# A change to a kernel

A Trainium2 kernel in raw Bass. Each change is traced through the code before it is run; then its result is given, and at the end why.

## The inputs

From the reference program:

~~~python
D_MODEL = 1024
BATCH = 1
SEQ = 1024
DEPTH = 1
CTX_LEN = 256
GRID_W = 64
N_MOD = 6
EPS = 1e-6
GLA_HEADS = 4
GLA_DK = 64
GLA_DV = 128
GLA_LR = 16
GLA_TAU = 16.0
GLA_CHUNK = 64
ML_HEADS = 4
ML_DH = 128
ML_CHUNK = 64
CONV_K = 3
N_GROUPS = 4
EXP_PER_GROUP = 8
N_EXPERTS = N_GROUPS * EXP_PER_GROUP
TOP_K = 2
D_EXPERT = 512
MOE_BLOCK = 128
GLA_QK_W = GLA_HEADS * GLA_DK
GLA_V_W = GLA_HEADS * GLA_DV
ML_W = ML_HEADS * ML_DH
MIX_W = GLA_V_W + ML_W
IN_SPLITS = (GLA_QK_W, GLA_QK_W, GLA_V_W, GLA_V_W, 2 * GLA_LR, 2 * ML_W, ML_W, ML_W, 2 * ML_HEADS, 2 * ML_HEADS)
IN_W = sum(IN_SPLITS)
MIX_WIDTH = 512
N_BRANCH = 4
MLA_HEADS = 8
QK_NOPE = 64
QK_ROPE = 32
V_HEAD = 64
Q_LORA = 384
KV_LORA = 256
ROPE_THETA = 10000.0
Q_BLOCK = 128
POOL_WINDOWS = (2, 4, 8, 16)
POOL_GROUP = MIX_WIDTH // 4
SSD_HEADS = 8
SSD_HEADDIM = 64
SSD_GROUPS = 2
SSD_STATE = 64
SSD_CHUNK = 128
CONV_WIDTH = 4
SSD_XBC = SSD_HEADS * SSD_HEADDIM + 2 * SSD_GROUPS * SSD_STATE
LRU_BLOCKS = 8
def setup_inputs(seed=0):
    out = dict(first_inputs(seed))
    for name, value in second_inputs(seed + 1).items():
        if name != "x":
            out[name + "_2"] = value
    return out
def setup_inputs(seed=0):
    import zlib
    import numpy as np
    out = dict(_drawn_inputs(seed))
    spreads = {}
    factors = {'ml_conv_b': 8.0,
     'ml_i_b': 8.0,
     'ml_norm_g': 3.014,
     'router_group_b': 3.49,
     'router_expert_b': 4.253,
     'q_norm_2': 8.0,
     'kv_norm_2': 8.0,
     'ssd_conv_b_2': 48.168,
     'ssd_d_2': 39.336,
     'lru_conv_b_2': 12.986,
     'lru_b_a_2': 200.0,
     'lru_b_i_2': 64.0,
     'g_ple_2': 200.0,
     'pool_scale_2': 5.961,
     'ssd_dt_bias_2': 64.0,
     'ssd_a_log_2': 8.0,
     'ssd_norm_2': 8.0,
     'lru_w_a_2': 2.925,
     'g_mlp_2': 3.628}
    for name, (base, spread) in spreads.items():
        noise = np.random.default_rng([zlib.crc32(name.encode()), seed]).standard_normal(out[name].shape)
        drawn = base * np.exp(spread * noise) if base else spread * noise
        out[name] = __import__('jax').numpy.asarray(drawn.astype(out[name].dtype))
    for name, factor in factors.items():
        out[name] = (out[name] * factor).astype(out[name].dtype)
    return out
~~~

## The kernel

This version passes the check below. Parts that the changes do not touch are left out, as marked.

~~~python
import math
from contextlib import ExitStack
import numpy as np
import concourse.bass as bass
from concourse import mybir
F32 = mybir.dt.float32
I32 = mybir.dt.int32
F32R = mybir.dt.float32r
U32 = mybir.dt.uint32
ALU = mybir.AluOpType
ACT = mybir.ActivationFunctionType
AX = mybir.AxisListType
P = 128
D = 1024
KD = D // P
SEQ, CTX = 1024, 256
TOT = CTX + SEQ
EPS = 1e-6
CH = 128
NCC, NCX = CTX // CH, SEQ // CH
NCH = NCC + NCX
GRID_W = 64
NEG = -1e30
BANK = 512
NE, NG, EG, DE = 32, 4, 8, 512
SLOT = 128
NBLK = SEQ * 2 // SLOT + NE
class Stage:
    def __init__(self, nc, name):
        self.nc, self.name, self.stack, self.used = nc, name, ExitStack(), []
# ... lines 31 to 37 left out
    def sb(self, name, shape, dt=F32):
        return self.stack.enter_context(self.nc.sbuf_tensor(f"{self.name}_{name}", shape, dt))
    def ps(self, name, shape=(P, BANK)):
        return self.stack.enter_context(self.nc.psum_tensor(f"{self.name}_{name}", list(shape), F32))
    def sem(self, name):
        self.used.append(self.nc.alloc_semaphore(f"{self.name}_{name}"))
        return self.used[-1]
    def sems(self, name, n):
        return [self.sem(f"{name}{i}") for i in range(n)]
class Steps:
    def __init__(self, eng, sem, n=0):
        self.eng, self.sem, self.n = eng, sem, n
    def then(self, ins):
        ins.then_inc(self.sem, 1)
        self.n = self.n + 1
        self.eng.wait_ge(self.sem, self.n)
# ... lines 54 to 64 left out
def product3(nc, out, w, x, first, last):
    nc.tensor.matmul(out, w[0], x[0], start=first, stop=False)
    nc.tensor.matmul(out, w[0], x[1], start=False, stop=False)
    return nc.tensor.matmul(out, w[1], x[0], start=False, stop=last)
def split(nc, name, t, high, rest, n):
    with Stage(nc, name) as s:
        rounded, left = s.sem("rounded"), s.sem("left")
# ... lines 72 to 85 left out
        self.raw = [s.sb(f"raw{j}", [P, size]) for j in range(2)]
        self.high = [s.sb(f"high{j}", [P, size], F32R) for j in range(2)]
        self.one, self.filled = s.sb("one", [P, 1]), s.sem("filled")
        self.low = [s.sb(f"low{j}", [P, size], F32R) for j in range(2)]
        self.w_in, self.rounded, self.split, self.used = s.sems("w_in", 2), s.sem("rounded"), s.sems("split", 2), s.sems("used", 2)
# ... lines 91 to 116 left out
        summed, out_taken, stored, x_in = s.sems("summed", 2), s.sems("taken", 2), s.sems("stored", 2), s.sems("x_in", 2)
# ... lines 118 to 169 left out
def gemm_tokens(nc, name, w, groups, width, h, hl, t0, nt, out_dram, beside=None):
    total, half = groups * nt, KD * width // 2
    conv, tiles_ = beside or (None, [])
    turn = {(x + 1) * total // len(tiles_) - 1: n for x, n in enumerate(tiles_)}
    with Stage(nc, name) as s:
        raw = s.sb("raw", [P, KD * width])
        wh = [s.sb(f"h{g}", [P, KD * width], F32R) for g in range(groups)]
        wl = [s.sb(f"l{g}", [P, KD * width], F32R) for g in range(groups)]
        ob = [s.sb(f"o{b}", [P, width]) for b in range(4)]
        ps = [s.ps(f"p{b}") for b in range(4)]
        w_in, summed, taken, stored = s.sems("w_in", 2), s.sem("summed"), s.sem("taken"), s.sems("stored", 4)
        rounded, parted = s.sem("rounded"), s.sem("parted")
        cut = [slice(x * half, (x + 1) * half) for x in range(2)]
# ... lines 183 to 220 left out
                def high(g):
                    for x in range(2):
                        act.wait_ge(w_in[x], g * 16 + 16)
                        nc.scalar.activation(wh[g][:, cut[x]], raw[:, cut[x]], ACT.Copy).then_inc(rounded, 1)
# ... lines 225 to 247 left out
        w_in, summed, out_taken = s.sems("w_in", unroll), s.sems("summed", unroll), s.sems("taken", unroll)
        stored, x_in = s.sems("stored", unroll), s.sems("x_in", unroll)
# ... lines 250 to 305 left out
        squared, used, summed = s.sem("squared"), s.sem("used"), s.sem("summed")
# ... lines 307 to 351 left out
        squared, used, inverted = s.sem("squared"), s.sem("used"), s.sem("inverted")
        meant, rooted, scaled, gained, left = s.sem("meant"), s.sem("rooted"), s.sem("scaled"), s.sem("gained"), s.sem("left")
# ... lines 354 to 405 left out
        ps, pt = [s.ps(f"p{j}") for j in range(3)], s.ps("pt")
        c_in, silu, w_in, used, taken = s.sem("c_in"), s.sem("silu"), s.sems("w_in", 3), s.sems("used", 3), s.sems("taken", 3)
        turned, own = s.sem("turned"), s.sem("own")
# ... lines 409 to 434 left out
                    mm = nc.tensor.transpose(pt[:, 2 * n:2 * n + 2], rows[:, n * P:(n + 1) * P], C["ident"][0:2, 0:2])
# ... lines 436 to 452 left out
        hh, hl = s.sb("hh", [P, KD, TOT], F32R), s.sb("hl", [P, KD, TOT], F32R)
# ... lines 454 to 472 left out
        half = conv.TILES // 2
        gemm_tokens(nc, "z3", A["w_in_v"], 2, 512, hh, hl, 0, NCH, R["z_v"], beside=(conv, range(0, half)))
        gemm_tokens(nc, "z4", A["w_in_g"], 2, 512, hh, hl, CTX, NCX, R["z_g"], beside=(conv, range(half, 2 * half)))
class GridConv:
    TILES, ROWS = 8, SEQ // GRID_W
    def __init__(self, nc, s, A, R):
        self.nc, self.A, self.R = nc, A, R
# ... lines 480 to 482 left out
        self.raw = [s.sb(f"raw{j}", [P, TOT]) for j in range(2)]
        self.out = [s.sb(f"out{j}", [P, TOT]) for j in range(2)]
        self.consts, self.x_in, self.zeroed, self.taken = s.sem("consts"), s.sems("x_in", 2), s.sem("zeroed"), s.sems("taken", 2)
        self.summed, self.gated, self.done, self.stored, self.own = (
            s.sems("summed", 2), s.sems("gated", 2), s.sems("done", 2), s.sems("stored", 2), s.sem("own"))
# ... lines 488 to 502 left out
        V, j, rows = self.nc.vector, n % 2, self.ROWS
        st = Steps(dve, self.own, self.steps)
        pad, padc, raw, out = self.pad[j], self.padc[j], self.raw[j], self.out[j]
# ... lines 506 to 523 left out
    def gate(self, act, n):
        j = n % 2
        act.wait_ge(self.summed[j], n // 2 + 1)
        self.nc.scalar.activation(self.out[j][:], self.out[j][:], ACT.Silu, bias=self.b[:, n:n + 1]).then_inc(self.gated[j], 1)
        act.wait_ge(self.done[j], n // 2 + 1)
        act.dma_start(self.R["mqk"][n], self.out[j][:]).then_inc(self.stored[j], 16)
        if n >= self.TILES - 2:
            act.wait_ge(self.stored[j], self.TILES // 2 * 16)
# ... lines 532 to 535 left out
        lr, up = s.sb("lr", [P, TOT]), s.sb("up", [P, 2, P])
        upb = s.sb("upb", [P, 4])
        room = room.rearrange("p a b -> p (a b)")
        raw = room[:, 0:4 * TOT].rearrange("p (n t) -> p n t", t=TOT)
# ... lines 540 to 544 left out
        got, summed, exped, own, zeroed = s.sem("got"), s.sem("summed"), s.sem("exped"), s.sem("own"), s.sem("zeroed")
# ... lines 546 to 631 left out
        cut, att_done, kt_done, masked, kt_taken, mid_done, o_done, stepped, o_taken, own = (
            s.sem(x) for x in ("cut", "att_done", "kt_done", "masked", "kt_taken", "mid_done", "o_done", "stepped", "o_taken", "own"))
# ... lines 634 to 680 left out
                        mm = nc.tensor.transpose(pk[:, q * CH:(q + 1) * CH], cur[:, q // 2, q % 2, 2, :], C["ident"][:])
# ... lines 682 to 709 left out
def mlstm_gates(nc, A, R, negm, cols, C):
    R64 = 64
    with Stage(nc, "mg") as s:
# ... lines 713 to 715 left out
        zeroed, got, exped, rows, turned, own = (s.sem(x) for x in ("zeroed", "got", "exped", "rows", "turned", "own"))
# ... lines 717 to 774 left out
                        mm = nc.tensor.transpose(ps[b][:, j * R64:(j + 1) * R64], (ig, t)[a][:, c * CH:(c + 1) * CH], C["ident"][0:R64, 0:R64])
                    mm.then_inc(turned, 1)
MS_CTX, MS_LAT = 6, 13
def mlstm_scan(nc, A, R, negm, cols, v, out, C):
# ... lines 779 to 801 left out
    with Stage(nc, "ms") as s:
# ... lines 803 to 805 left out
        got, start = s.sem("got"), s.sem("start")
        with nc.Block() as block:
# ... lines 808 to 813 left out
            def _(act):
                act.wait_ge(got, 48)
                def cut(w, n, c, i):
# ... lines 817 to 826 left out
            def _(dve):
# ... lines 828 to 836 left out
                def args(w, n, c, i):
                    st = own(w, n, i, 0)
                    last = CH - 1 if w.d == 0 else 0
# ... lines 840 to 847 left out
                        st.then(V.tensor_tensor(w.arg[:], w.arg[:], C["cut"][:, w.d].unsqueeze(1).broadcast_to([P, H, CH]), ALU.min))
# ... lines 849 to 881 left out
            def _(pe):
# ... lines 883 to 886 left out
                def first(w, n, c, i):
# ... lines 888 to 893 left out
                        mm = nc.tensor.transpose(w.pk[:, h * CH:(h + 1) * CH], w.kcur[:, h, :], C["ident"][:])
# ... lines 895 to 899 left out
                def second(w, n, c, i):
# ... lines 901 to 919 left out
def mixer_norm(nc, A, R, out, mixT, C):
    H = 8
    with Stage(nc, "mn") as s:
        gate = s.sb("gate", [P, NCX, 2 * 512])
        sq, y = [s.sb(f"sq{j}", [P, D]) for j in range(4)], [s.sb(f"y{j}", [P, D]) for j in range(2)]
        ss, gn = s.sb("ss", [P, NCX, H]), s.sb("gn", [P, KD])
        pt = [[s.ps(f"pt{j}{x}") for x in range(2)] for j in range(2)]
        got, added, squared, reduced, meant, rooted, inverted, gated = (
            s.sem(x) for x in ("got", "added", "squared", "reduced", "meant", "rooted", "inverted", "gated"))
        normed, y_done, turned, moved = s.sems("normed", 2), s.sems("y_done", 2), s.sems("turned", 2), s.sems("moved", 2)
        flat = lambda x: x.rearrange("p a n -> p (a n)")
        heads = lambda x: x.rearrange("p (h e) -> p h e", h=H)
        with nc.Block() as block:
# ... lines 933 to 964 left out
            def _(act):
                S = nc.scalar
                with act.Fori(0, NCX // 4) as i:
                    for j in range(4):
# ... lines 969 to 971 left out
                        S.activation(sq[j][:], flat(out[:, 0, bass.ds(c, 1), :]), ACT.Square).then_inc(squared, 1)
                act.wait_ge(meant, 1)
                S.activation(ss[:], ss[:], ACT.Sqrt).then_inc(rooted, 1)
                act.wait_ge(got, 48)
                S.activation(gate[:, :, 0:512], gate[:, :, 0:512], ACT.Silu).then_inc(gated, 1)
                S.activation(gate[:, :, 512:1024], gate[:, :, 512:1024], ACT.Sigmoid).then_inc(gated, 1)
                with act.Fori(0, NCX // 2) as i:
                    for j in range(2):
                        act.wait_ge(turned[j], i + 1)
# ... lines 981 to 984 left out
            def _(pe):
                with pe.Fori(0, NCX // 2) as i:
                    for j in range(2):
# ... lines 988 to 990 left out
                            mm = nc.tensor.transpose(pt[j][n // 4][:, n % 4 * CH:(n % 4 + 1) * CH], y[j][:, n * CH:(n + 1) * CH], C["ident"][:])
                        mm.then_inc(turned[j], 1)
def add_scaled(nc, gain):
    return lambda ns, out, ps, n, a, m, side: nc.vector.scalar_tensor_tensor(out, ps, gain(n), side, ALU.mult, ALU.add)
def router_logits(nc, A, R, h, L, C):
    with Stage(nc, "rl") as s:
        w, b = s.sb("w", [P, KD, NG + NE]), s.sb("b", [P, NG + NE])
        row = [s.sb(f"row{j}", [P, D]) for j in range(2)]
        pl, pt = [s.ps(f"pl{j}") for j in range(2)], [[s.ps(f"pt{j}{x}") for x in range(2)] for j in range(2)]
        got, logits, biased, turned, moved, stored = s.sem("got"), s.sem("logits"), s.sem("biased"), s.sem("turned"), s.sem("moved"), s.sems("stored", 2)
        with nc.Block() as block:
            @block.sync
            def _(sp):
                sp.dma_start(w[:], A["router_w"]).then_inc(got, 16)
                sp.dma_start(b[:], A["router_b"].broadcast_to([P, NG + NE])).then_inc(got, 16)
                for c in range(NCX):
                    sp.wait_ge(moved, 2 * c + 2)
                    sp.dma_start(R["h2rows"][c * P:(c + 1) * P, :], row[c % 2][:]).then_inc(stored[c % 2], 16)
                for j in range(2):
                    sp.wait_ge(stored[j], 16 * NCX // 2)
            @block.tensor
            def _(pe):
                pe.wait_ge(got, 32)
                for c in range(NCX):
# ... lines 1015 to 1022 left out
                        mm = nc.tensor.transpose(pt[c % 2][k // 4][:, k % 4 * P:(k % 4 + 1) * P], h[:, k, c * P:(c + 1) * P], C["ident"][:])
                    mm.then_inc(turned, 1)
            @block.vector
            def _(dve):
                dve.wait_ge(got, 32)
                for c in range(NCX):
                    dve.wait_ge(logits, c + 1)
                    nc.vector.tensor_tensor(L[:, c, :], pl[c % 2][:, 0:NG + NE], b[:], ALU.add).then_inc(biased, 1)
            @block.scalar
            def _(act):
                for c in range(NCX):
                    act.wait_ge(turned, c + 1)
                    if c >= 2:
                        act.wait_ge(stored[c % 2], 16 * (c // 2))
                    for x in range(2):
                        nc.scalar.activation(row[c % 2][:, x * BANK:(x + 1) * BANK], pt[c % 2][x][:], ACT.Copy).then_inc(moved, 1)
def route(nc, A, R, L, dest, wt, owner, pairs, C):
    with Stage(nc, "rt") as s:
        oh, ohn = s.sb("oh", [P, NCX, NG]), s.sb("ohn", [P, NCX, NG])
        t8, gm, gs = s.sb("t8", [P, NCX]), s.sb("gm", [P, NCX]), s.sb("gs", [P, NCX])
        em, top, topi, topf = s.sb("em", [P, NCX, NE]), s.sb("top", [P, NCX, 8]), s.sb("topi", [P, NCX, 8], U32), s.sb("topf", [P, NCX, 2])
        hot, both, base = s.sb("hot", [P, NCX, 2, NE]), s.sb("both", [P, NCX, NE]), s.sb("base", [P, NCX, NE])
        cnt, nb, cum, one = s.sb("cnt", [P, NE]), s.sb("nb", [P, NE]), s.sb("cum", [P, NE]), s.sb("one", [P, NE])
# ... lines 1046 to 1052 stand in the diff
        with nc.Block() as block:
# ... lines 1054 to 1060 stand in the diff
            def _(pool):
                nc.gpsimd.memset(zero[:], 0).then_inc(noted, 1)
                nc.gpsimd.iota(tok[:], pattern=[[P, NCX], [0, 16]], base=0, channel_multiplier=1).then_inc(noted, 1)
                pool.wait_ge(noted, 2)
                pool.wait_ge(placed, 1)
                pool.wait_ge(filled, 16)
                for c in range(NCX):
                    for k in range(2):
                        nc.gpsimd.indirect_dma_start(out=R["slots"], out_offset=bass.IndirectOffsetOnAxis(ap=dest[:, c, k:k + 1], axis=0),
# ... lines 1070 to 1072 left out
            def _(dve):
                V = nc.vector
                st = Steps(dve, own)
                gl, el = L[:, :, 0:NG], L[:, :, NG:NG + NE]
# ... lines 1077 to 1089 left out
                for g in range(NG):
                    part = em[:, :, g * EG:(g + 1) * EG]
# ... lines 1092 to 1099 left out
                for k in range(2):
                    st.then(V.tensor_tensor(hot[:, :, k, :], ids[:].unsqueeze(1).broadcast_to([P, NCX, NE]),
                                            topf[:, :, k:k + 1].broadcast_to([P, NCX, NE]), ALU.is_equal))
                V.tensor_tensor(both[:], hot[:, :, 0, :], hot[:, :, 1, :], ALU.add).then_inc(hots, 1)
                st.then(V.tensor_tensor(t8[:], top[:, :, 1], top[:, :, 0], ALU.subtract))
# ... lines 1105 to 1108 left out
                st.then(V.tensor_tensor(wt[:, :, 0], gs[:], t8[:], ALU.mult))
                st.then(V.tensor_tensor(wt[:, :, 1], wt[:, :, 0], gm[:], ALU.mult))
                dve.wait_ge(counted, 1)
                st.then(V.tensor_copy(cnt[:], pc[:, 0:NE]))
                st.then(V.memset(nb[:], 1.0))
                st.then(V.memset(one[:], 1.0))
                for j in range(1, SEQ // SLOT):
# ... lines 1116 to 1126 stand in the diff
                st.then(V.tensor_scalar(before[:], before[:], float(SLOT), None, ALU.mult))
                st.then(V.tensor_tensor(base[:], pos[:, 0:NCX * NE].rearrange("p (c e) -> p c e", e=NE),
                                        before[:].unsqueeze(1).broadcast_to([P, NCX, NE]), ALU.add))
                for k in range(2):
                    st.then(V.tensor_tensor(hot[:, :, k, :], hot[:, :, k, :], base[:], ALU.mult))
                st.then(V.tensor_reduce(destf[:], hot[:], AX.X, ALU.add))
                V.tensor_copy(dest[:], destf[:]).then_inc(placed, 1)
# ... lines 1134 to 1140 left out
            def _(pe):
                pe.wait_ge(hots, 1)
                for c in range(NCX):
                    for j in range(c):
                        nc.tensor.matmul(pos[:, c * NE:(c + 1) * NE], C["ones"][:], both[:, j, :], start=(j == 0), stop=False)
                    nc.tensor.matmul(pos[:, c * NE:(c + 1) * NE], C["earlier"][:], both[:, c, :], start=(c == 0), stop=True)
                for c in range(NCX):
                    mm = nc.tensor.matmul(pc[:, 0:NE], C["ones"][:], both[:, c, :], start=(c == 0), stop=(c == NCX - 1))
                mm.then_inc(counted, 1)
# ... lines 1150 to 1191 stand in the diff
                    pool.wait_ge(carried, b)
                    pool.dma_start(idx[j][:], R["slots"][bass.ds(b * SLOT, SLOT), :]).then_inc(idx_in, 16)
                    pool.wait_ge(idx_in, b * 16 + 16)
                    nc.gpsimd.tensor_tensor(carry[:], C["ones"][:, 0:1], C["ones"][:, 0:1], ALU.add).then_inc(carried, 1)
                    nc.gpsimd.indirect_dma_start(out=x[j][:], out_offset=None, in_=R["h2rows"],
                                                 in_offset=bass.IndirectOffsetOnAxis(ap=idx[j][:, 0:1], axis=0)).then_inc(x_in[j], 16)
                gather(0, 0)
                n = count(pool)
# ... lines 1200 to 1299 stand in the diff
                    act.wait_ge(stored[j], n * 16)
                S.activation(hid[:, 0:1], hid[:, 0:1], ACT.Copy)
# ... lines 1302 to 1333 stand in the diff
        y = [s.sb(f"y{j}", [P, D]) for j in range(2)]
        pt = [[s.ps(f"pt{j}{h}") for h in range(2)] for j in range(2)]
        got, mixed, turned, added, own = s.sems("got", 2), s.sem("mixed"), s.sem("turned"), s.sem("added"), s.sem("own")
        with nc.Block() as block:
            @block.gpsimd
            def _(pool):
                for c in range(NCX):
                    if c >= 2:
                        pool.wait_ge(mixed, c - 1)
                    for k in range(2):
                        nc.gpsimd.indirect_dma_start(out=r[c % 2][k][:], out_offset=None, in_=R["yrows"],
                                                     in_offset=bass.IndirectOffsetOnAxis(ap=dest[:, c, k:k + 1], axis=0)).then_inc(got[c % 2], 16)
            @block.vector
            def _(dve):
                st = Steps(dve, own)
                for c in range(NCX):
                    dve.wait_ge(got[c % 2], 32 * (c // 2 + 1))
                    if c >= 2:
                        dve.wait_ge(turned, c - 1)
                    st.then(nc.vector.tensor_scalar(y[c % 2][:], r[c % 2][0][:], wt[:, c, 0:1], None, ALU.mult))
                    nc.vector.scalar_tensor_tensor(y[c % 2][:], r[c % 2][1][:], wt[:, c, 1:2], y[c % 2][:], ALU.mult, ALU.add).then_inc(mixed, 1)
                    dve.wait_ge(turned, c + 1)
                    for k in range(KD):
                        xs = x[:, k, c * P:(c + 1) * P]
                        nc.vector.scalar_tensor_tensor(xs, pt[c % 2][k // 4][:, k % 4 * P:(k % 4 + 1) * P], mod[:, 5 * KD + k, 0:1], xs, ALU.mult, ALU.add).then_inc(added, 1)
            @block.tensor
            def _(pe):
                for c in range(NCX):
# ... lines 1362 to 1365 left out
                        mm = nc.tensor.transpose(pt[c % 2][k // 4][:, k % 4 * P:(k % 4 + 1) * P], y[c % 2][:, k * P:(k + 1) * P], C["ident"][:])
                    mm.then_inc(turned, 1)
def first_block(nc, A, R, C):
    with Stage(nc, "b1") as s:
# ... lines 1370 to 1373 left out
        with Stage(nc, "mix") as m:
# ... lines 1375 to 1388 left out
                mixer_norm(nc, A, R, out, mixT, C)
            mixh, mixl = m.sb("mixh", [P, KD, SEQ], F32R), m.sb("mixl", [P, KD, SEQ], F32R)
            split(nc, "mixs", mixT, mixh, mixl, KD)
            gemm(nc, "wo", A["w_out"], KD, KD, lambda k, a, m: (mixh[:, k, a:a + m], mixl[:, k, a:a + m]), SEQ,
# ... lines 1393 to 1399 stand in the diff
                own = q.sem("own")
                load(nc, "l2", [(x[:], R["x1"].rearrange("k p t -> p k t")), (gain[:, 0, :], A["norm2_g"])])
                with nc.Block() as block:
                    @block.vector
# ... lines 1404 to 1409 left out
                route(nc, A, R, L, dest, wt, owner, pairs, C)
            experts(nc, A, R, owner, pairs, C)
# ... lines 1412 to 1417 left out
MH, NOPE, ROPE, VH = 8, 64, 32, 64
# ... lines 1419 to 1424 left out
def rope_tables(nc, A, cosf, sinf):
    with Stage(nc, "rope") as s:
        pos, inv = s.sb("pos", [P, SEQ], I32), s.sb("inv", [P, 1])
        got, angled, own = s.sem("got"), s.sem("angled"), s.sem("own")
        with nc.Block() as block:
            @block.sync
            def _(sp):
                sp.dma_start(pos[:], A["positions"].broadcast_to([P, SEQ])).then_inc(got, 16)
# ... lines 1433 to 1454 left out
def rotate(nc, name, q, n, cosf, sinf, swap):
    with Stage(nc, name) as s:
# ... lines 1457 to 1459 left out
        swapped, taken, own = s.sems("swapped", two), s.sems("taken", two), s.sem("own")
        with nc.Block() as block:
            @block.tensor
            def _(pe):
                with pe.Fori(0, n // two) as i:
                    for j in range(two):
                        pe.wait_ge(taken[j], i)
# ... lines 1467 to 1481 left out
def attention(nc, q, k, v, o, C):
    QB = SEQ // P
    SCALE = (NOPE + ROPE) ** -0.5
    with Stage(nc, "at") as s:
# ... lines 1486 to 1488 left out
        S = [s.ps(f"S{j}", [P, 2 * BANK]) for j in range(2)]
        T = [s.ps(f"T{j}") for j in range(2)]
        O = [s.ps(f"O{j}") for j in range(2)]
        cut, scored, maxed, exped, turned, moved, summed, taken, own = (
            s.sem(x) for x in ("cut", "scored", "maxed", "exped", "turned", "moved", "summed", "taken", "own"))
        NT = sum(-(-(b + 1) // 4) for b in range(QB))
        before = [sum(-(-(x + 1) // 4) for x in range(b)) for b in range(QB)]
# ... lines 1496 to 1555 left out
                                    mm = nc.tensor.transpose(T[(before[b] + g) % 2][:, (x - 4 * g) * P:(x - 4 * g + 1) * P], pr[b % 2][:, x * P:(x + 1) * P], C["ident"][:])
# ... lines 1557 to 1565 left out
def to_channels(nc, name, o, nt, nk, dst, gain, C):
    with Stage(nc, name) as s:
# ... lines 1568 to 1570 left out
        cut, turned, moved, got = s.sem("cut"), s.sem("turned"), s.sem("moved"), s.sem("got")
# ... lines 1572 to 1583 left out
                        mm = nc.tensor.transpose(ps[:, k * P:(k + 1) * P], cur[:, k * P:(k + 1) * P], C["ident"][:])
# ... lines 1585 to 1684 left out
def rglru(nc, A, R, C):
    with Stage(nc, "lr") as s:
# ... lines 1687 to 1693 left out
        got, x_in, convd, summed, gated, ready, own, stored, done, act_own, gelued = (
            s.sem("got"), s.sems("x_in", 2), *(s.sem(n) for n in ("convd", "summed", "gated", "ready", "own")), s.sems("stored", 2),
            *(s.sem(n) for n in ("done", "act_own", "gelued")))
        with nc.Block() as block:
# ... lines 1698 to 1749 left out
            def _(act):
                S = nc.scalar
# ... lines 1752 to 1777 left out
SH, SHD, SDN = 8, 64, 64
# ... lines 1779 to 1833 left out
def ssd_decays(nc, A, R, dt, a, acs, tot, eacs, back, incl, C):
    with Stage(nc, "sa") as s:
# ... lines 1836 to 1840 left out
        with nc.Block() as block:
# ... lines 1842 to 1874 left out
            def _(act):
                S = nc.scalar
# ... lines 1877 to 1886 left out
def ssd(nc, A, R, C):
    with Stage(nc, "sd") as s:
# ... lines 1889 to 1894 left out
        with Stage(nc, "ss") as q:
            abc, L, M = q.sb("abc", [P, SH, P]), q.sb("L", [P, SH, P]), q.sb("M", [P, SH, P])
            bc, btc, cc = q.sb("bc", [P, P]), q.sb("btc", [P, P]), q.sb("cc", [P, 2, P])
            xdt, xb, S, t, dsk = (q.sb(n, [P, SH * SHD]) for n in ("xdt", "xb", "S", "t", "dsk"))
            d8 = q.sb("d8", [P, SH])
            rows, cb, yd, yo, new = q.ps("rows", [P, 2 * BANK]), q.ps("cb"), q.ps("yd"), q.ps("yo"), q.ps("new")
            got, own, cut, rowed, ready, exped, masked, summed, xb_done = (q.sem(n) for n in (
# ... lines 1902 to 1904 left out
            with nc.Block() as block:
# ... lines 1906 to 1940 left out
                def _(pe):
                    mmul = nc.tensor.matmul
# ... lines 1943 to 1971 left out
        with Stage(nc, "sg") as q:
            z, ms = q.sb("z", [P, NCK, SH * SHD]), q.sb("ms", [P, NCK])
            got, own, silu, rooted = (q.sem(n) for n in ("got", "own", "silu", "rooted"))
# ... lines 1975 to 1996 left out
def gated_products(nc, name, w, kb, h, y, turns, acc):
    with Stage(nc, name) as s:
# ... lines 1999 to 2002 left out
        py = [s.ps(f"y{j}", [P, 2 * BANK]) for j in range(2)]
        summed, gated, taken, own = s.sem("summed"), s.sem("gated"), s.sems("taken", 2), s.sem("own")
        y_in, y_high, y_split = s.sem("y_in"), s.sem("y_high"), s.sem("y_split")
        with nc.Block() as block:
# ... lines 2007 to 2013 left out
            def _(pe):
                for b in range(turns):
                    with pe.Fori(0, KD // 2) as i:
                        for j in range(2):
                            pe.wait_ge(W.split[j], i + b * KD // 2 + 1)
                            pe.wait_ge(taken[j], i + b * KD // 2)
                            for c in range(2):
                                cut = slice(c * BANK, (c + 1) * BANK)
# ... lines 2022 to 2025 left out
                            for c in range(2):
                                cut = slice(c * BANK, (c + 1) * BANK)
# ... lines 2028 to 2063 left out
def second_block(nc, A, R, C, out):
    tiles_of = lambda r: r.rearrange("k p t -> p k t")
    with Stage(nc, "b2") as s:
        gains = s.sb("gains", [P, 4, KD])
        high, rest = s.sb("high", [P, KD, SEQ], F32R), s.sb("rest", [P, KD, SEQ], F32R)
# ... lines 2069 to 2101 left out
def feed_forward(nc, A, pair, x):
    with Stage(nc, "ff") as s:
# ... lines 2104 to 2107 left out
        taken, squared, rounded, left = s.sems("taken", 2), s.sem("squared"), s.sem("hid_rounded"), s.sems("left", 2)
        half = KD // 2
        with nc.Block() as block:
# ... lines 2111 to 2144 left out
            def _(dve):
                for q in range(4):
# ... lines 2147 to 2153 left out
                    with dve.Fori(0, half) as i:
                        for j in range(2):
                            dve.wait_ge(W.used[j], i + (q * KD + half + 1))
                            onto = x[:, bass.ds(i * 2 + j, 1), :]
                            nc.vector.tensor_tensor(onto, onto, ps[j][:].unsqueeze(1), ALU.add).then_inc(taken[j], 1)
# ... lines 2159 to 2186 left out
def lay_out(I):
# ... lines 2188 to 2204 left out
    up = np.zeros((P, 2, P), np.float32)
# ... lines 2206 to 2213 left out
    gate = np.zeros((2, 64, 1), np.float32)
# ... lines 2215 to 2217 left out
    t = np.arange(P)
    keep = np.stack([t[:, None] <= t[None], t[:, None] >= t[None]], 1)
    A["keep"] = keep.astype(np.int32)
    A["cut"] = np.where(keep, 0.0, NEG).astype(np.float32)
    A["cutq"] = A["cut"][:, 1]
    A["ident"] = np.eye(P, dtype=np.float32)
    pick = np.zeros((64, 8, P), np.float32)
# ... lines 2225 to 2228 left out
    A["earlier"] = (t[:, None] < t[None]).astype(np.float32)
    A["mix_g"] = columns(np.concatenate([I["gla_norm_g"][0], I["ml_norm_g"][0]]))
    A["w_out"] = tiles(I["w_out"][0])
    A["norm2_g"], A["final_g"] = columns(I["norm2_g"][0]), columns(I["final_norm_g"])
# ... lines 2233 to 2239 stand in the diff
    lay_out_second(I, A)
    return A
def lay_out_second(I, A):
    J = {k[:-2]: v for k, v in I.items() if k.endswith("_2")}
    w = J["w_in"][0]
    cq, ckv, kr, po, z, xbc, dt, lg, lx, gates = np.split(w, np.cumsum([384, 256, 32, 512, 512, 768, 8, 512, 512]), axis=1)
    last = np.zeros((D, P), w.dtype)
    last[:, NOPE:NOPE + ROPE], last[:, NOPE + ROPE:NOPE + ROPE + SH] = kr, dt
    A["w_in2"] = tiles(np.concatenate([cq, ckv, po, xbc, lg, lx, last], 1))
# ... lines 2249 to 2254 left out
    half = ROPE // 2
# ... lines 2256 to 2283 left out
    gate = tiles(gates).reshape(4, KD, P, D)
# ... lines 2285 to 2300 left out
~~~

## The check

Each version is built for the chip and then run in the instruction-level simulator with its race detector on. The run must end, and the outputs must be finite and agree with the reference within bounds. A version can fail by a data race, a semaphore race, a deadlock, NaN or inf, wrong values, a read of memory that it has not written, or a refusal by the build. The simulator fills memory that was never written with NaN and refuses most reads of bytes that still belong to an earlier tile.

## Change 1, to the kernel above

~~~diff
--- before.py
+++ after.py
@@ -1046,7 +1046,7 @@
         before = s.sb("before", [P, NE])
         destf, ids = s.sb("destf", [P, NCX, 2]), s.sb("ids", [P, NE])
         tok, zero = s.sb("tok", [P, NCX, 16], I32), s.sb("zero", [P, (NBLK + 1) * 16], I32)
-        bids, evens, le = s.sb("bids", [P, NBLK + 2]), s.sb("evens", [P, NBLK + 2]), s.sb("le", [P, NBLK + 2, NE])
+        bids, evens, le = s.sb("bids", [P, NBLK + 4]), s.sb("evens", [P, NBLK + 4]), s.sb("le", [P, NBLK + 4, NE])
         pos, pc = s.ps("pos"), s.ps("pc")
         got, hots, counted, exps, placed, filled, noted, scattered, own = (
             s.sem(x) for x in ("got", "hots", "counted", "exps", "placed", "filled", "noted", "scattered", "own"))
@@ -1054,7 +1054,7 @@
             @block.sync
             def _(sp):
                 sp.dma_start(ids[:], A["expert_ids"].broadcast_to([P, NE])).then_inc(got, 16)
-                sp.dma_start(bids[:], A["block_ids"].broadcast_to([P, NBLK + 2])).then_inc(got, 16)
+                sp.dma_start(bids[:], A["block_ids"].broadcast_to([P, NBLK + 4])).then_inc(got, 16)
                 sp.wait_ge(noted, 1)
                 sp.dma_start(R["slots"].rearrange("(p a) n -> p (a n)", p=P), zero[:]).then_inc(filled, 16)
             @block.gpsimd
@@ -1116,11 +1116,11 @@
                     st.then(V.scalar_tensor_tensor(nb[:], cnt[:], float(SLOT * j), nb[:], ALU.is_gt, ALU.add))
                 st.then(V.tensor_tensor_scan(out=cum[:], data0=one[:], data1=nb[:], initial=0.0, op0=ALU.mult, op1=ALU.add))
                 st.then(V.tensor_tensor(before[:], cum[:], nb[:], ALU.subtract))
-                st.then(V.scalar_tensor_tensor(evens[:], bids[:], 2.0, cum[:, NE - 1:NE].broadcast_to([P, NBLK + 2]), ALU.mult, ALU.is_lt))
+                st.then(V.scalar_tensor_tensor(evens[:], bids[:], 2.0, cum[:, NE - 1:NE].broadcast_to([P, NBLK + 4]), ALU.mult, ALU.is_lt))
                 st.then(V.tensor_reduce(one[:, 0:1], evens[:], AX.X, ALU.add))
                 st.then(V.tensor_copy(pairs[:], one[:, 0:1]))
-                st.then(V.tensor_tensor(le[:], bids[:].unsqueeze(2).broadcast_to([P, NBLK + 2, NE]),
-                                        cum[:].unsqueeze(1).broadcast_to([P, NBLK + 2, NE]), ALU.is_ge))
+                st.then(V.tensor_tensor(le[:], bids[:].unsqueeze(2).broadcast_to([P, NBLK + 4, NE]),
+                                        cum[:].unsqueeze(1).broadcast_to([P, NBLK + 4, NE]), ALU.is_ge))
                 st.then(V.tensor_reduce(bids[:], le[:], AX.X, ALU.add))
                 st.then(V.tensor_scalar(bids[:], bids[:], float(NE - 1), None, ALU.min))
                 st.then(V.tensor_copy(owner[:], bids[:]))
@@ -1150,42 +1150,44 @@
 def experts(nc, A, R, owner, pairs, C):
     U = 4 * D
     with Stage(nc, "ex") as s:
-        raw = [s.sb(f"raw{r}", [P, U]) for r in range(3)]
-        wh, wl = ({u: s.sb(f"{n}{u}", [P, U], F32R) for u in "guo"} for n in ("wh", "wl"))
+        w = [s.sb(f"w{r}", [P, U]) for r in range(6)]
         idx, x, y = ([s.sb(f"{n}{j}", shape, dt) for j in range(2)] for n, shape, dt in (
             ("idx", [P, 16], I32), ("x", [P, D], F32), ("y", [P, D], F32)))
-        xh, xl = ([s.sb(f"{n}{j}", [P, KD, P], F32R) for j in range(2)] for n in ("xh", "xl"))
-        hid, hh, hl = s.sb("hid", [P, DE]), s.sb("hh", [P, DE // P, P], F32R), s.sb("hl", [P, DE // P, P], F32R)
+        xT = [s.sb(f"xT{j}", [P, KD, P]) for j in range(2)]
+        hid, hT = s.sb("hid", [P, DE]), s.sb("hT", [P, DE // P, P])
         px, py, pg, pu, pt = s.ps("px", [P, 2 * BANK]), s.ps("py", [P, 2 * BANK]), s.ps("pg"), s.ps("pu"), s.ps("pt")
         carry = s.sb("carry", [P, 1])
-        raw_in, idx_in, x_in, stored = s.sems("raw_in", 3), s.sem("idx_in"), s.sems("x_in", 2), s.sems("stored", 2)
-        (carried, rounded, left, used, turned, xh_done, xl_done, silu, hid_done, h_turned, hh_done, hl_done, taken) = (s.sem(n) for n in (
-            "carried", "rounded", "left", "used", "turned", "xh_done", "xl_done", "silu", "hid_done", "h_turned", "hh_done", "hl_done", "taken"))
+        w_in, idx_in, x_in, stored = s.sems("w_in", 6), s.sem("idx_in"), s.sems("x_in", 2), s.sems("stored", 2)
+        (carried, used, turned, xT_done, silu, hid_done, h_turned, hT_done, taken) = (s.sem(n) for n in (
+            "carried", "used", "turned", "xT_done", "silu", "hid_done", "h_turned", "hT_done", "taken"))
         turn = lambda t: t.rearrange("p (k t) -> p k t", t=P)
-        half = lambda t, x: t[:, x * 2 * D:(x + 1) * 2 * D]
         with nc.Block() as block:
             def count(eng):
                 return eng.value_load(pairs[0:1, 0:1], min_val=NE // 2, max_val=NBLK // 2)
             @block.sync
             def _(sp):
                 def unit(m, slot, e, part):
-                    if not isinstance(m, int) or m >= 3:
-                        sp.wait_ge(left, m * 2 - 4)
-                    sp.dma_start(raw[slot][:], A["expert_w"][e * 3 + part]).then_inc(raw_in[slot], 16)
+                    if not isinstance(m, int) or m >= 6:
+                        sp.wait_ge(used, m - 5)
+                    sp.dma_start(w[slot][:], A["expert_w"][e * 3 + part]).then_inc(w_in[slot], 16)
                 first = sp.value_load(owner[0:1, 1:2], min_val=0, max_val=NE - 1)
                 unit(0, 0, 0, 0)
                 unit(1, 1, 0, 1)
                 unit(2, 2, first, 0)
-                unit(3, 0, 0, 2)
+                unit(3, 3, 0, 2)
+                sp.dma_start(w[4][:], A["expert_w"][first * 3 + 1]).then_inc(w_in[4], 16)
+                second = sp.value_load(owner[0:1, 2:3], min_val=0, max_val=NE - 1)
+                sp.dma_start(w[5][:], A["expert_w"][second * 3]).then_inc(w_in[5], 16)
+                unit(6, 0, first, 2)
                 n = count(sp)
                 with sp.Fori(0, n) as i:
                     for j in range(2):
                         b = i * 2 + j
-                        after = sp.value_load(owner[0:1, bass.ds(b + 1, 1)], min_val=0, max_val=NE - 1)
                         later = sp.value_load(owner[0:1, bass.ds(b + 2, 1)], min_val=0, max_val=NE - 1)
-                        unit(b * 3 + 4, 1, after, 1)
-                        unit(b * 3 + 5, 2, later, 0)
-                        unit(b * 3 + 6, 0, after, 2)
+                        last = sp.value_load(owner[0:1, bass.ds(b + 3, 1)], min_val=0, max_val=NE - 1)
+                        unit(b * 3 + 7, 3 * j + 1, later, 1)
+                        unit(b * 3 + 8, 3 * j + 2, last, 0)
+                        unit(b * 3 + 9, 3 * (1 - j), later, 2)
             @block.gpsimd
             def _(pool):
                 def gather(b, j):
@@ -1200,100 +1202,68 @@
                 with pool.Fori(0, n) as i:
                     for j in range(2):
                         b = i * 2 + j
-                        if j:
-                            pool.wait_ge(turned, b)
-                            pool.wait_ge(x_in[0], i * 16 + 16)
-                        else:
-                            pool.wait_ge(turned, b)
-                            pool.wait_ge(x_in[1], i * 16)
+                        pool.wait_ge(turned, b)
+                        pool.wait_ge(x_in[1 - j], i * 16 + 16 * j)
                         gather(b + 1, 1 - j)
             @block.tensor
             def _(pe):
-                def rows_turned(b, i, j):
+                mmul = nc.tensor.matmul
+                def rows_turned(i, j):
                     pe.wait_ge(x_in[j], i * 16 + 16)
                     for k in range(KD):
                         mm = nc.tensor.transpose(px[:, k * P:(k + 1) * P], x[j][:, k * P:(k + 1) * P], C["ident"][:])
                     mm.then_inc(turned, 1)
-                def up(u, out, start, j, halves=(0, 1)):
-                    for x_ in halves:
-                        pe.wait_ge(left, start + x_ + 1)
-                        for k in range(4 * x_, 4 * x_ + 4):
-                            cut = slice(k * DE, (k + 1) * DE)
-                            mm = product3(nc, out[:], (xh[j][:, k, :], xl[j][:, k, :]), (wh[u][:, cut], wl[u][:, cut]), k == 0, k == KD - 1)
+                def up(slot, out, j, ks):
+                    for k in ks:
+                        mm = mmul(out[:], xT[j][:, k, :], w[slot][:, k * DE:(k + 1) * DE], start=(k == 0), stop=(k == KD - 1))
+                    if k == KD - 1:
                         mm.then_inc(used, 1)
-                def hid_turned(b):
-                    pe.wait_ge(hid_done, b + 1)
-                    for k in range(DE // P):
-                        mm = nc.tensor.transpose(pt[:, k * P:(k + 1) * P], hid[:, k * P:(k + 1) * P], C["ident"][:])
-                    mm.then_inc(h_turned, 1)
-                rows_turned(0, 0, 0)
-                pe.wait_ge(xl_done, 1)
-                up("g", pg, 0, 0)
+                rows_turned(0, 0)
+                pe.wait_ge(xT_done, 1)
+                pe.wait_ge(w_in[0], 16)
+                up(0, pg, 0, range(KD))
                 n = count(pe)
                 with pe.Fori(0, n) as i:
                     for j in range(2):
                         b = i * 2 + j
-                        pe.wait_ge(xl_done, b + 1)
-                        rows_turned(b + 1, i + j, 1 - j)
-                        up("u", pu, b * 6 + 2, j)
-                        pe.wait_ge(xl_done, b + 2)
+                        pe.wait_ge(xT_done, b + 1)
+                        rows_turned(i + j, 1 - j)
+                        pe.wait_ge(w_in[1 + 3 * j], i * 16 + 16)
+                        up(1 + 3 * j, pu, j, range(KD))
+                        pe.wait_ge(xT_done, b + 2)
                         pe.wait_ge(silu, b + 1)
-                        up("g", pg, b * 6 + 4, 1 - j, (0,))
-                        hid_turned(b)
-                        up("g", pg, b * 6 + 4, 1 - j, (1,))
-                        pe.wait_ge(hl_done, b + 1)
+                        pe.wait_ge(w_in[2 + 3 * j], i * 16 + 16)
+                        up(2 + 3 * j, pg, 1 - j, range(4))
+                        pe.wait_ge(hid_done, b + 1)
+                        for k in range(DE // P):
+                            mm = nc.tensor.transpose(pt[:, k * P:(k + 1) * P], hid[:, k * P:(k + 1) * P], C["ident"][:])
+                        mm.then_inc(h_turned, 1)
+                        up(2 + 3 * j, pg, 1 - j, range(4, KD))
+                        o = 3 * (1 - j)
+                        pe.wait_ge(w_in[o], i * 16 + (16 if j == 0 else 32))
+                        pe.wait_ge(hT_done, b + 1)
                         pe.wait_ge(taken, b)
-                        for x_ in range(2):
-                            pe.wait_ge(left, b * 6 + (7 + x_))
-                            for k in range(2 * x_, 2 * x_ + 2):
-                                for g in range(2):
-                                    cut = slice(k * D + g * BANK, k * D + (g + 1) * BANK)
-                                    mm = product3(nc, py[:, g * BANK:(g + 1) * BANK], (hh[:, k, :], hl[:, k, :]),
-                                                  (wh["o"][:, cut], wl["o"][:, cut]), k == 0, k == DE // P - 1)
-                            mm.then_inc(used, 1)
+                        for k in range(DE // P):
+                            for g in range(2):
+                                mm = mmul(py[:, g * BANK:(g + 1) * BANK], hT[:, k, :], w[o][:, k * D + g * BANK:k * D + (g + 1) * BANK],
+                                          start=(k == 0), stop=(k == DE // P - 1))
+                        mm.then_inc(used, 1)
             @block.scalar
             def _(act):
                 S = nc.scalar
-                def high(u, slot, loads, x_):
-                    act.wait_ge(raw_in[slot], loads * 16 + 16)
-                    S.activation(half(wh[u], x_), half(raw[slot], x_), ACT.Copy).then_inc(rounded, 1)
-                def rows_high(b, j):
-                    act.wait_ge(turned, b + 1)
-                    S.activation(xh[j][:], turn(px[:]), ACT.Copy).then_inc(xh_done, 1)
-                def gate(b):
-                    act.wait_ge(hid_done, b)
-                    S.activation(hid[:], pg[:], ACT.Silu).then_inc(silu, 1)
-                rows_high(0, 0)
-                for m, u in enumerate("gu"):
-                    for x_ in range(2):
-                        high(u, m, 0, x_)
-                act.wait_ge(used, 2)
+                act.wait_ge(used, 1)
                 S.activation(hid[:], pg[:], ACT.Silu).then_inc(silu, 1)
-                for m, u in ((2, "g"), (3, "o")):
-                    for x_ in range(2):
-                        high(u, m % 3, m // 3, x_)
                 act.wait_ge(C["cleared"], 16)
                 n = count(act)
                 with act.Fori(0, n) as i:
                     for j in range(2):
                         b = i * 2 + j
-                        rows_high(b + 1, 1 - j)
-                        for x_ in range(2):
-                            act.wait_ge(used, b * 6 + (3 + x_))
-                            high("u", 1, b + 1, x_)
+                        act.wait_ge(used, b * 3 + 3)
                         act.wait_ge(h_turned, b + 1)
-                        S.activation(hh[:], turn(pt[:]), ACT.Copy).then_inc(hh_done, 1)
-                        for x_ in range(2):
-                            act.wait_ge(used, b * 6 + (5 + x_))
-                            if x_:
-                                gate(b + 1)
-                            high("g", 2, b + 1, x_)
-                        act.wait_ge(used, b * 6 + 7)
-                        high("o", 0, b + 2, 0)
-                        act.wait_ge(used, b * 6 + 8)
+                        S.activation(hid[:], pg[:], ACT.Silu).then_inc(silu, 1)
+                        act.wait_ge(used, b * 3 + 4)
                         act.wait_ge(stored[j], i * 16)
                         S.activation(y[j][:], py[:], ACT.Copy).then_inc(taken, 1)
-                        high("o", 0, b + 2, 1)
                         act.wait_ge(taken, b + 1)
                         act.dma_start(R["yrows"][bass.ds(b * SLOT, SLOT), :], y[j][:]).then_inc(stored[j], 16)
                 for j in range(2):
@@ -1302,32 +1272,19 @@
             @block.vector
             def _(dve):
                 V = nc.vector
-                def low(u, slot, order, x_):
-                    dve.wait_ge(rounded, order + 1)
-                    V.tensor_tensor(half(wl[u], x_), half(raw[slot], x_), half(wh[u], x_).bitcast(F32), ALU.subtract).then_inc(left, 1)
-                def rows_rest(b, j):
-                    dve.wait_ge(xh_done, b + 1)
-                    V.tensor_tensor(xl[j][:], turn(px[:]), xh[j][:].bitcast(F32), ALU.subtract).then_inc(xl_done, 1)
-                rows_rest(0, 0)
-                for m, u in enumerate("gugo"):
-                    for x_ in range(2):
-                        low(u, m % 3, m * 2 + x_, x_)
+                dve.wait_ge(turned, 1)
+                V.tensor_copy(xT[0][:], turn(px[:])).then_inc(xT_done, 1)
                 n = count(dve)
                 with dve.Fori(0, n) as i:
                     for j in range(2):
                         b = i * 2 + j
-                        rows_rest(b + 1, 1 - j)
-                        low("u", 1, b * 6 + 8, 0)
-                        dve.wait_ge(used, b * 6 + 4)
+                        dve.wait_ge(turned, b + 2)
+                        V.tensor_copy(xT[1 - j][:], turn(px[:])).then_inc(xT_done, 1)
+                        dve.wait_ge(used, b * 3 + 2)
                         dve.wait_ge(silu, b + 1)
                         V.tensor_tensor(hid[:], hid[:], pu[:], ALU.mult).then_inc(hid_done, 1)
-                        low("u", 1, b * 6 + 9, 1)
-                        dve.wait_ge(hh_done, b + 1)
-                        V.tensor_tensor(hl[:], turn(pt[:]), hh[:].bitcast(F32), ALU.subtract).then_inc(hl_done, 1)
-                        for x_ in range(2):
-                            low("g", 2, b * 6 + (10 + x_), x_)
-                        for x_ in range(2):
-                            low("o", 0, b * 6 + (12 + x_), x_)
+                        dve.wait_ge(h_turned, b + 1)
+                        V.tensor_copy(hT[:], turn(pt[:])).then_inc(hT_done, 1)
 def combine(nc, A, R, dest, wt, mod, x, C):
     with Stage(nc, "cb") as s:
         r = [[s.sb(f"r{j}{k}", [P, D]) for k in range(2)] for j in range(2)]
@@ -1393,7 +1350,7 @@
                  add_scaled(nc, lambda n: mod[:, bass.ds(n + 2 * KD, 1), 0]), evac_on="vector",
                  out_dram=R["x1"], side_dram=A["xT"].rearrange("p k t -> k p t"))
         with Stage(nc, "moe") as m:
-            dest, wt, owner, pairs = m.sb("dest", [P, NCX, 2], I32), m.sb("wt", [P, NCX, 2]), m.sb("owner", [P, NBLK + 2], I32), m.sb("pairs", [P, 1], I32)
+            dest, wt, owner, pairs = m.sb("dest", [P, NCX, 2], I32), m.sb("wt", [P, NCX, 2]), m.sb("owner", [P, NBLK + 4], I32), m.sb("pairs", [P, 1], I32)
             with Stage(nc, "route") as q:
                 x, h, gain = q.sb("x", [P, KD, SEQ]), q.sb("h", [P, KD, SEQ]), q.sb("gain", [P, 2, KD])
                 L = q.sb("L", [P, NCX, NG + NE])
@@ -2233,7 +2190,7 @@
     A["router_w"] = np.concatenate([I["router_group_w"][0], I["router_expert_w"][0]], 1).reshape(KD, P, NG + NE).transpose(1, 0, 2)
     A["router_b"] = np.concatenate([I["router_group_b"][0], I["router_expert_b"][0]])[None]
     A["expert_ids"] = np.arange(NE, dtype=np.float32)[None]
-    A["block_ids"] = np.arange(NBLK + 2, dtype=np.float32)[None]
+    A["block_ids"] = np.arange(NBLK + 4, dtype=np.float32)[None]
     up = I["expert_w_in"][0].reshape(NE, KD, P, 2, DE).transpose(0, 3, 2, 1, 4).reshape(NE, 2, P, 4 * D)
     down = I["expert_w_out"][0].reshape(NE, 1, 4, P, D).transpose(0, 1, 3, 2, 4).reshape(NE, 1, P, 4 * D)
     A["expert_w"] = np.concatenate([up, down], 1).reshape(NE * 3, P, 4 * D)
~~~

### Trace

1. The hunks, in order.
 - route: `bids`, `evens` and `le` grow from NBLK+2 to NBLK+4 columns. The DMA of `block_ids`, the compare with `cum` and the build of `le` follow.
 - experts, buffers: `raw`, `wh`, `wl`, `xh`, `xl`, `hh`, `hl` go; six fp32 slots `w`, two `xT` and one `hT` come. Semaphores `w_in` (6), `xT_done`, `hT_done` replace the split ones.
 - experts, sync: slot numbers, three more loads before the loop, lookups two and three blocks ahead.
 - experts, gpsimd: the two branches of waits are folded into one.
 - experts, tensor: plain fp32 matmuls replace `product3`; one `used` per unit.
 - experts, scalar: SiLU and the copy of `py` remain.
 - experts, vector: copies of `px` and `pt` replace the subtractions.
 - `owner` and `A["block_ids"]` grow to NBLK+4.

2. Sizes. NBLK = 1024*2/128 + 32 = 48, so the row is 52 wide in `bids`, `evens`, `le`, `owner` and `block_ids` alike. The furthest index is `b + 3` with b at most 47, that is 50. This is inside 52, and all of it is written by `tensor_copy(owner[:], bids[:])`. Six slots of 16 KiB take 96 KiB where raw, high and low took 144 KiB, so space shrinks.

3. Which unit sits in which slot? PE uses unit 0 = gate(0). In block b it then uses 3b+1 = up(b), 3b+2 = gate(b+1) and 3b+3 = out(b). With slot = unit mod 6, b=0 uses slots 1, 2, 3 and b=1 uses 4, 5, 0. PE indexes `1 + 3*j`, `2 + 3*j`, `3*(1 - j)`: the same. SP loads 3b+7 (up of b+2) into `3*j + 1`, 3b+8 (gate of b+3) into `3*j + 2`, 3b+9 (out of b+2) into `3*(1 - j)`. For b=0 that is 7→1, 8→2, 9→3; for b=1, 10→4, 11→5, 12→0. Experts `later` and `last` are owners b+2 and b+3, as needed. The preloads 4, 5 and 6 use owners 1, 2 and 1: up(1), gate(2), out(1). Every expert gets at least one block through `memset(nb[:], 1.0)`, so block 0 belongs to expert 0.

4. Can a load overwrite a slot in use? Unit m waits `used >= m - 5`, which is the increment after unit m-6. Unit 6 waits for 1 (gate(0) done) and unit 12 for 7 (unit 6 done). The order holds.

5. Does PE wait for the right load? Slots 1 to 5 are each on load i+1 in trip i: `i * 16 + 16`. Slot 0 already had unit 0, so out at j=1 waits `i*16 + 32`. A new load of a slot starts only after PE used the former one, which had waited for its full 16, so no two loads of a slot share the count in flight.

6. PSUM and rows. `rows_turned(i + j, 1 - j)` writes `px` after `xT_done >= b+1`, the copy of block b. DVE writes `xT[1-j]` after `turned >= b+2`; the last reader of that buffer, block b-1's up product, stands earlier on PE, and the Trainium skill says matmuls complete in program order. `pg` is restarted only after `silu >= b+1`; `pu` is rewritten after PE's wait for `hid_done`; `pt` after `hT_done`; `py` after `taken >= b`.

7. `hid`: ACT writes SiLU(b+1) after `used >= 3b+3` and `h_turned >= b+1`, and DVE multiplies after `silu` and `used >= 3b+2`. For b=0 the values 3, 1 and 2 match the order up=2, gate=3, out=4. ACT takes `py` at `used >= 3b+4`. PE's order in b=0 needs `hid_done` 1, which DVE gives from silu 1 and used 2, both earlier. No cycle appears.

8. Pool: `x_in[1 - j] >= i*16 + 16*j` equals both old branches, since j=0 gives `x_in[1] >= i*16` and j=1 gives `x_in[0] >= i*16 + 16`. `turned >= b` means the rows of block b-1 have left `x[1-j]`.

9. Operands: fp32 SBUF feeds matmuls into fp32 PSUM, with outputs of 512 columns, one bank. `xT[j][:, k, :]` and `hT[:, k, :]` are 128 by 128. DVE copies read PSUM and write SBUF. These are legal.

10. What happens to the last loads? Let B = 2n. PE stops after unit 3(B-1)+3 = 3B. SP's last trip issues units 3B+4, 3B+5, 3B+6, and the trip before issues 3B+1 to 3B+3. So six loads, one for each slot, have no PE use and no `w_in` wait. Formerly ACT's `high` waited on `raw_in` for every load, those beyond the end included. These waits went with the removed block.

11. Does another line close this? SP ends with `unit(b*3 + 9, 3 * (1 - j), later, 2)` and the gpsimd function follows at once; there is no `sp.wait_ge(w_in[...])`. ACT waits only for `stored` at the end. Unit 3B+6 waits `used >= 3B+1`, the very last PE increment, so it is issued when the stage is almost over. It moves 128 × 4096 × 4 = 2 MiB. The Trainium skill says the completion semaphore is the ordering an author has for a DMA; engines reaching the end of their programs do not supply it.

12. Consequences. The stage `ex` closes and its semaphores and SBUF go to later stages. `Stage.sem` collects every semaphore in `self.used`; the code that acts on this list is left out, but later stages count from zero, and a reset of `w_in` there would be unordered with the outstanding +16. The memory is also released: a later stage within `b1` can be placed over slot 0, the slot of unit 3B+6 (3·(1−1) = 0). Its writes would be unordered with the weight DMA. Both follow from the same missing wait.

13. Ranking: slots, counts and PSUM order are sound. The fault is the six weight loads that nothing awaits, present on every schedule. The semaphore reset at stage exit would come before the first reuse of the bytes, but its code is unseen; the reuse of the freed SBUF by a later stage rests on the allocation by `ExitStack`. The forecast is a failure, most likely reported as a data race on the reused slots, with a semaphore race close behind.

Verdict before the run: it fails with a data race (chance of passing: 10 in 100).

### Result

The version failed with a semaphore race.

~~~text
SemaphoreRace: Pool (I-5911) clears semaphore 103:ex_w_in0 from 336 to 0 but is not ordered after these increments of it, which may then land after it:
  SP (I-5545) (incremented it to 336)
~~~

## Trying a fix

Steps 10 to 12 found it. The clear by Pool (I-5911) of `ex_w_in0` meets the load by SP (I-5545): 336 is 21 loads, `n` + 2 with `n` = 19, the last unawaited. Slots 1 to 5 end unawaited at `n * 16 + 16`; SP must await all six.

~~~diff
--- before.py
+++ after.py
@@ -1189,4 +1189,6 @@
                         unit(b * 3 + 8, 3 * j + 2, last, 0)
                         unit(b * 3 + 9, 3 * (1 - j), later, 2)
+                for r in range(6):
+                    sp.wait_ge(w_in[r], n * 16 + (32 if r == 0 else 16))
             @block.gpsimd
             def _(pool):
~~~

Slot 0 gets units 0 and 6 plus one load per trip, the others one preload plus one per trip, so SP waits for every load before the stage ends. That covers both the clear and the reuse of the slots. A count set too high would deadlock, but 19 trips give exactly 336 for slot 0. `n * 16` already serves as a wait value on ACT. A further fault hidden behind the first is the remaining risk, and it looks small. Chance of passing: 90 in 100.

The patched version passed the check.

The run confirms that the waits reach their counts and that no second fault was hidden; the patched version was not run on a chip. The patch cures the fault: data and counts are both ordered before the stage ends. "SP must await all six" is too strong: another engine, such as ACT beside its `stored` waits, could await them.

## Why change 1 failed

The rule comes from the message: a clear must be ordered after every earlier increment of the semaphore, which may otherwise land after it. PE's last wait on slot 0, `i * 16 + (16 if j == 0 else 32)`, stops at 18 × 16 + 32 = 320. Before the change, `act.wait_ge(raw_in[slot], loads * 16 + 16)` awaited every load.

A chip could be harmed (not run). The Trainium skill's DMA page says only the full count means the data has landed, and a DMA semaphore must be 0 at first use. A late increment, or late bytes in released SBUF, could reach a later stage that reuses them.

The trace in hindsight. Steps 10 and 11 found the cause. Step 13 then chose the wrong consequence: "most likely reported as a data race on the reused slots, with a semaphore race close behind". It had just said that the reset at stage exit would come before the first reuse of the bytes, and that order argues for naming the semaphore race first. The data race also needed a later stage to be placed over those slots, which no step established. Step 10 is loose as well: the six surplus loads are all issued in the last trip of SP's loop, three for each value of `j`, not three in each of two trips; the count of six stands.

The printed lines favoured the semaphore. `sem` appends each allocated semaphore to `self.used`, so a stage keeps a list of its own semaphores, while later stages such as `combine` count theirs from zero. Working out the last count (n + 2 loads on slot 0, PE waiting for n + 1) would have shown an increment that no wait covers before the stage ends. The slots, `used` values and owner indices of steps 2 to 5 hold on recounting, and the patched version passed with them unchanged.

To carry over. Where loads are issued past the last use, as when a change removes the only work that waited for them, compare each DMA semaphore's total increments with its highest wait before the stage ends. If increments remain and nothing else orders them, a clear at stage exit is not ordered after them, and it may be reported before any reuse of the bytes.
